# A change to a kernel

A Trainium2 kernel in raw Bass. Each change is traced through the code before it is run; then its result is given, and at the end why.

## The inputs

From the reference program:

~~~python
D_MODEL = 1024
BATCH = 1
SEQ = 512
DEPTH = 1
CHUNK = 64
Q_BLOCK = 128
MIX_WIDTH = D_MODEL
CONV_CH = MIX_WIDTH // 2
CONV_K = 31
N_HEADS = 8
V_HEAD_DIM = (MIX_WIDTH - CONV_CH) // N_HEADS
QK_NOPE_DIM = 64
QK_ROPE_DIM = 32
QK_HEAD_DIM = QK_NOPE_DIM + QK_ROPE_DIM
Q_LORA_RANK = D_MODEL // 4
KV_LORA_RANK = D_MODEL // 8
ROPE_THETA = 10000.0
IN_WIDTH = 2 * CONV_CH + Q_LORA_RANK + KV_LORA_RANK + QK_ROPE_DIM
N_GROUPS = 4
EXPERTS_PER_GROUP = 8
N_EXPERTS = N_GROUPS * EXPERTS_PER_GROUP
TOP_K = 2
D_EXPERT = D_MODEL // 4
EPS = 1e-6
DEPTH_2 = 2
HEAD_DIM = 64
SWA_Q_HEADS = 8
SWA_KV_HEADS = 2
SWA_G = SWA_Q_HEADS // SWA_KV_HEADS
DSA_Q_HEADS = 8
DSA_KV_HEADS = 1
DSA_G = DSA_Q_HEADS // DSA_KV_HEADS
IDX_HEADS = 8
IDX_DIM = 32
TOPK_MAX = 256
WINDOW = 128
BLOCK = 128
PLE_DIM = 256
MIX_WIDTH_2 = (SWA_Q_HEADS + DSA_Q_HEADS) * HEAD_DIM
D_FF = -(-(8 * D_MODEL) // (3 * 256)) * 256
DN_ALPHA = (2 * DEPTH_2) ** 0.25
DN_BETA = (8 * DEPTH_2) ** -0.25
NEG = -1e30
def setup_inputs(seed=0):
    out = dict(first_inputs(seed))
    for name, value in second_inputs(seed + 1).items():
        if name != "x":
            out[name + "_2"] = value
    return out
def setup_inputs(seed=0):
    import zlib
    import numpy as np
    out = dict(_drawn_inputs(seed))
    spreads = {}
    factors = {'b_ada': 4.89,
     'norm_mix': 8.0,
     'conv_b': 8.0,
     'conv_ln_g': 8.0,
     'conv_ln_b': 8.0,
     'q_a_norm': 8.0,
     'kv_a_norm': 8.0,
     'q_norm': 8.0,
     'k_norm': 8.0,
     'norm_ffn': 7.461,
     'b_group': 64.0,
     'b_expert': 8.0,
     'attn_sinks_2': 8.0,
     'idx_k_g_2': 64.0,
     'idx_k_b_2': 64.0}
    for name, (base, spread) in spreads.items():
        noise = np.random.default_rng([zlib.crc32(name.encode()), seed]).standard_normal(out[name].shape)
        drawn = base * np.exp(spread * noise) if base else spread * noise
        out[name] = __import__('jax').numpy.asarray(drawn.astype(out[name].dtype))
    for name, factor in factors.items():
        out[name] = (out[name] * factor).astype(out[name].dtype)
    return out
~~~

## The kernel

This version passes the check below. Parts that the changes do not touch are left out, as marked.

~~~python
from contextlib import ExitStack
import numpy as np
import concourse.bass as bass
from concourse import mybir
P = 128
F32, F32R, BF16, I32 = mybir.dt.float32, mybir.dt.float32r, mybir.dt.bfloat16, mybir.dt.int32
ALU = mybir.AluOpType
ACT = mybir.ActivationFunctionType
AX = mybir.AxisListType.X
S, D = 512, 1024
T, C8 = S // P, D // P
CONV, TAPS = 512, 31
# ... lines 13 to 23 left out
EPS, LN_EPS = 1e-6, 1e-5
NEG = -1e30
HD = 64
# ... lines 27 to 30 left out
LAYERS = 2
ALPHA = (2 * LAYERS) ** 0.25
# ... lines 33 to 50 left out
UNITS = [(kind, t, h) for kind, t in [("a", t) for t in WINDOWED[:-1]] + [("b", t) for t in WINDOWED] + [("a", 0)] for h in range(8)]
TURN_AT = {8 * (T - 1) - 5 + n: 9 + n for n in range(5)}
TAKEN = -3e38
PICKS = KTOP // 8
# ... lines 55 to 60 stand in the diff
    def __init__(self, before=None):
        self.before = before or [0] * 8
        self.uses = [0] * 8
        self.where = {}
        self.next = 0
    def take(self, key, bank=None, among=8):
        if bank is None:
            bank = self.next % among
            self.next = bank + 1
        self.where[key] = (bank, self.uses[bank])
        self.uses[bank] += 1
class Chain:
    def __init__(self, eng, sem):
        self.eng, self.sem, self.n = eng, sem, 0
    def mark(self, ins):
        ins.then_inc(self.sem, 1)
        self.n += 1
    def settle(self):
        self.eng.wait_ge(self.sem, self.n)
    def link(self, ins):
        self.mark(ins)
        self.settle()
# ... lines 83 to 85 left out
def plan_first():
# ... lines 87 to 106 left out
        for half in range(2):
# ... lines 108 to 120 left out
    for t in range(T):
        b.take(("o", t), bank=6 + t % 2)
# ... lines 123 to 132 left out
        for half in range(t == 0, 2):
# ... lines 134 to 148 left out
        for half in range(2):
# ... lines 150 to 181 left out
        for half in range(2):
# ... lines 183 to 189 left out
        for half in range(2):
            b.take(("pp", t, half))
    for half in range(2):
        b.take(("x1T", T - 1, half))
    for t in range(T):
        for half in range(2):
            b.take(("pg", t, half))
    for t in range(T):
        for half in range(2):
# ... lines 199 to 203 left out
    pe.matmul(ps, xh, wh, start=start, stop=False)
    pe.matmul(ps, xh, wl, start=False, stop=False)
    return pe.matmul(ps, xl, wh, start=False, stop=stop)
def build(nc, i, out, stop=None):
    ctx = ExitStack()
    with ctx:
        arena = ctx.enter_context(nc.sbuf_tensor("arena", [P, ARENA], F32))
# ... lines 211 to 218 left out
        def at(off, *shape, dt=F32):
            n = int(np.prod(shape))
            ap = arena[:, off:off + n]
            if dt == BF16:
                ap = arena[:, off:off + n // 2].bitcast(BF16)
            elif dt == I32:
                ap = ap.bitcast(I32)
            if len(shape) == 2:
                return ap.rearrange("p (a b) -> p a b", a=shape[0])
            if len(shape) == 3:
                return ap.rearrange("p (a b c) -> p a b c", a=shape[0], b=shape[1])
            if len(shape) == 4:
                return ap.rearrange("p (a b c d) -> p a b c d", a=shape[0], b=shape[1], c=shape[2])
            return ap
# ... lines 233 to 239 left out
        def sem(name):
            return ctx.enter_context(nc.semaphore(name))
        bank = [ctx.enter_context(nc.psum_tensor(f"bank{n}", [P, 512], F32)) for n in range(8)]
# ... lines 243 to 247 left out
        ident_b = new(P, dt=BF16)
        chunk_mask = new(P, dt=BF16)
# ... lines 250 to 255 left out
        half_neg = new(T)
# ... lines 257 to 301 left out
        bst = new(T, 2, 6)
        bag = new(T, 2)
        lrs = new(T)
# ... lines 305 to 309 left out
        X = new(T, D)
# ... lines 311 to 318 left out
        ADA = {0: (ada_ring, 0, 1), 1: (ada_ring, 0, 1), 2: (ada_h, 1, 1), 3: (ada_h, 1, 1), 4: (ada_ring, 0, 2), 5: (ada_ring, 0, 2),
# ... lines 320 to 361 left out
        H0 = cursor[0] - C8 * S - T * D
        Q = at(H0, T, NH, QK)
        rope_t = KT.rearrange("p h n -> p (h n)")[:, 0:4 * T * NH * 16].rearrange("p (k n) -> p k n", k=4)
        O = at(H0, T, NH * VD)
# ... lines 366 to 372 left out
        Yin = at(off, T, 2, D)
        XsT = at(off, C8, XCOLS)
        off += C8 * XCOLS
        XW_hi = [part(f"window_hi{n}", H0 + T * D + 2 * n * C8 * P, C8, P) for n in range(2)]
        XW_lo = [part(f"window_lo{n}", H0 + T * D + (2 * n + 1) * C8 * P, C8, P) for n in range(2)]
        AT = gate_a[:, 0:4 * P].rearrange("p (s c m) -> p s c m", s=2, c=2)
        Y = at(H0, 4, D)
        row_hot, slot_row_hot, slot_tile_hot = (at(H0 + T * D + n * 2 * T * P, 2 * T, P) for n in range(3))
# ... lines 381 to 397 left out
        OH = [route(T, NE) for _ in range(2)]
# ... lines 399 to 405 left out
        pre = [route(NE) for _ in range(2)]
# ... lines 407 to 443 left out
        gu_lo = [part("gate_up_lo0", offB + C8 * rest, 2, C8, P), part("gate_up_lo1", H0, 2, C8, P)]
        HT_hi = part("ht_hi", H0 + T * D, C8, S)
        a_hi = [part(f"product_hi{n}", H0 + 2 * D + n * S, S) for n in range(2)]
        a_lo = [part(f"product_lo{n}", H0 + 3 * D + n * S, S) for n in range(2)]
        o = offB + C8 * IN2
        w_o2 = at(o, C8, D)
        gu_hi = [part(f"gate_up_hi{n}", o + 4 * D + n * 2 * D, 2, C8, P) for n in range(2)]
# ... lines 451 to 456 stand in the diff
        HT_lo = part("ht_lo", o, C8, S)
        SF = at(o + C8 * S, 2, S)
        o += T * IN2
# ... lines 460 to 470 left out
        R = at(o + 5 * S, 2, S)
        rt = H.rearrange("p t n -> p (t n)").rearrange("p (k n) -> p k n", k=4)
        O2 = at(H0, 2, T, 512)
        PLB = H
        lnG, lnB = gate_a, gate_f
# ... lines 476 to 480 left out
        class Use:
            def __init__(self, banks):
                self.b = banks
            def begin(self, pe, key, i=0):
# ... lines 485 to 487 left out
                return bank[n]
            def full(self, ins, key):
                ins.then_inc(bank_full[self.b.where[key][0]], 1)
            def read(self, eng, key, i=0):
                n, u = self.b.where[key]
                eng.wait_ge(bank_full[n], self.b.before[n] + u + 1 + i * self.b.uses[n])
                return bank[n]
            def free(self, ins, key):
                ins.then_inc(bank_free[self.b.where[key][0]], 1)
# ... lines 497 to 504 left out
        u2 = Use(b2)
        class Sig:
            def __init__(self, name, per):
                self.sem, self.per, self.n = sem(name), per, 0
            def inc(self, ins):
                ins.then_inc(self.sem, 1)
                self.n += 1
            def wait(self, eng, layer, k):
                eng.wait_ge(self.sem, layer * self.per + k)
# ... lines 514 to 522 left out
        s_apart = sem("apart")
# ... lines 524 to 577 left out
        m_ya = sem("down_copied_a")
        m_yb = sem("down_copied_b")
        m_st = [sem(f"rows_moved{n}") for n in range(4)]
        GATHERED = 16
# ... lines 582 to 589 stand in the diff
        d_in2 = [sem(f"w_in2_loaded{n}") for n in range(len(IN_CUTS))]
        d_o2 = sem("w_o_loaded")
        d_pg = sem("w_pg_loaded")
        d_sm = sem("layer_small_loaded")
# ... lines 594 to 598 left out
        y_kst = Sig("key_stats", 1)
        y_krs = Sig("key_rstd", 1)
        y_rot = Sig("rotated", 6)
        s_w1 = sem("second_rows_weighted")
        y_ix = Sig("index_scores_added", 3 * IXH)
        y_sel = Sig("selected", 3)
        y_neg = Sig("negated_max2", 64)
        y_pv = Sig("values_weighted2", 56)
        y_sinkd = Sig("sink_differences", T)
        y_sinke = Sig("sink_exponentials", T)
        y_mst = Sig("ln1_stats", T)
# ... lines 610 to 617 stand in the diff
        y_glo = Sig("w_pg_low_parts", C8)
        y_dhi = Sig("down_high_parts", FC)
        y_dlo = Sig("down_low_parts", FC)
# ... lines 621 to 632 left out
        def apart(eng):
            eng.sem_inc(s_apart, 1)
# ... lines 635 to 643 left out
        def weighted2(eng, n, l):
# ... lines 645 to 647 left out
            else:
                y_pv.wait(eng, l, n - n // 8 + 1)
# ... lines 650 to 653 left out
        def _(sp):
            sp.dma_start(c_in, i["c"].rearrange("b (p c) -> (b p) c", c=C8)).then_inc(s_c, 16)
            def load_ada(j, n):
                dst, k, _ = ADA[j]
                sp.dma_start(dst, i["w_ada"][0, :, j * 512:(j + n) * 512].rearrange("(p c) n -> p c n", c=C8)).then_inc(s_ada[k], 16)
            load_ada(0, 2)
            for t in range(T):
                sp.dma_start(X[:, t], i["x"][0, t * P:(t + 1) * P]).then_inc(s_x, 16)
# ... lines 662 to 714 left out
                            refill(r * NE + it * 4 + s, it * 4 + s, it * 4 + s - 2, s)
            for s in range(2):
                sp.wait_ge(m_y, n_rounds * NE - 4 + s + 1 + M_CREDIT)
# ... lines 718 to 728 stand in the diff
                def load_in(j):
                    a, b = IN_CUTS[j]
                    sp.dma_start(w_in2[j], of("w_in_2").rearrange("a (p c) n -> (a p) c n", c=C8)[:, :, a:b]).then_inc(d_in2[j], 16)
                sp.wait_ge(b_free, l + 1)
                apart(sp)
                load_in(0)
                sp.dma_start(sinks, of("attn_sinks_2").rearrange("a n -> (a n)").partition_broadcast(P)).then_inc(d_sm, 16)
                sp.dma_start(ix_g, of("idx_k_g_2").rearrange("a n -> (a n)").partition_broadcast(P)).then_inc(d_sm, 16)
                sp.dma_start(ix_b, of("idx_k_b_2").rearrange("a n -> (a n)").partition_broadcast(P)).then_inc(d_sm, 16)
                sp.wait_ge(a_free, l + 1)
                apart(sp)
                for j in range(1, len(IN_CUTS)):
                    load_in(j)
                sp.wait_ge(layer_in, l * T + T)
                apart(sp)
                sp.dma_start(w_o2, of("w_o_2").rearrange("a (m p) n -> (a p) m n", p=P)).then_inc(d_o2, 16)
                u2.read(sp, TURNED[-1], l)
                apart(sp)
                sp.dma_start(lnG, of("ln1_g_2").rearrange("a n -> (a n)").partition_broadcast(P)).then_inc(d_ln1, 16)
                sp.dma_start(lnB, of("ln1_b_2").rearrange("a n -> (a n)").partition_broadcast(P)).then_inc(d_ln1, 16)
                u2.read(sp, ("oT", 0), l)
                apart(sp)
# ... lines 751 to 754 left out
                apart(sp)
# ... lines 756 to 761 left out
                y_x1.wait(sp, l, T)
                apart(sp)
                sp.dma_start(lnG, of("ln2_g_2").rearrange("a n -> (a n)").partition_broadcast(P)).then_inc(d_ln2, 16)
                sp.dma_start(lnB, of("ln2_b_2").rearrange("a n -> (a n)").partition_broadcast(P)).then_inc(d_ln2, 16)
                u2.read(sp, ("pg", T - 1, 1), l)
                apart(sp)
                for f in range(FC):
                    if f >= DN_SLOTS:
                        y_dlo.wait(sp, l, f - DN_SLOTS + 1)
                        apart(sp)
                    sp.dma_start(w_dn[:, f % DN_SLOTS], of("w_down_2").rearrange("a (f p) n -> f (a p) n", p=P)[f]).then_inc(d_dn[f % DN_SLOTS], 16)
            for t in range(T):
                sp.wait_ge(layer_in, LAYERS * T + t + 1)
                sp.dma_start(out[0, t * P:(t + 1) * P], X[:, t]).then_inc(s_out, 16)
            sp.wait_ge(s_out, 16 * T)
        small = [(columns, i["columns"]), (rows, i["rows"].partition_broadcast(P)),
# ... lines 778 to 780 left out
        def _(pool):
# ... lines 782 to 787 left out
            own.mark(pool.memset(chunk_mask, 0.0))
            own.mark(pool.memset(own_mask, 0.0))
            own.mark(pool.memset(prev_mask, 0.0))
            own.mark(pool.memset(half_neg, -0.5))
            own.mark(pool.memset(eps_col, EPS))
            own.mark(pool.memset(U[:, :, 0:PAD], 0.0))
            own.settle()
            own.mark(pool.affine_select(ident, ident, [[-1, P]], ALU.not_equal, 1.0, base=0, channel_multiplier=1))
            own.mark(pool.affine_select(before_me, before_me, [[1, P]], ALU.is_gt, 0.0, base=0, channel_multiplier=-1))
            own.mark(pool.memset(chunk_mask[0:CHUNK, CHUNK:P], NEG))
            own.mark(pool.affine_select(own_mask, own_mask, [[-1, P]], ALU.is_ge, NEG, base=0, channel_multiplier=1))
            own.mark(pool.affine_select(prev_mask, prev_mask, [[1, P]], ALU.is_gt, NEG, base=0, channel_multiplier=-1))
            own.settle()
            pool.tensor_copy(ident_b, ident).then_inc(s_const, 1)
            pool.wait_ge(s_ss, T)
            own.link(pool.tensor_scalar(rstd, ss, 1.0 / D, EPS, ALU.mult, ALU.add))
            pool.tensor_tensor(rstd, rstd, half_neg, ALU.pow).then_inc(s_rstd, 1)
            pool.wait_ge(s_win, 16)
            pool.dma_start(gate_a, i["b_ada"][0, 2 * D:3 * D].partition_broadcast(P), allow_slow_non_contiguous=True).then_inc(s_gates, 16)
            pool.dma_start(gate_f, i["b_ada"][0, 5 * D:6 * D].partition_broadcast(P), allow_slow_non_contiguous=True).then_inc(s_gates, 16)
# ... lines 808 to 810 left out
            own.settle()
            pool.tensor_tensor(r_q[:, 0], r_q[:, 0], half_neg, ALU.pow).then_inc(s_latr, 1)
            pool.tensor_tensor(r_q[:, 1], r_q[:, 1], half_neg, ALU.pow).then_inc(s_latr, 1)
# ... lines 814 to 821 left out
            own.settle()
# ... lines 823 to 826 left out
            pool.tensor_tensor(rstd, rstd, half_neg, ALU.pow).then_inc(s_rstd2, 1)
# ... lines 828 to 836 left out
            with pool.Fori(0, n_rounds) as r:
                with pool.Fori(0, NE // 4) as it:
                    own.restart()
                    for s in range(4):
# ... lines 841 to 845 left out
                        apart(pool)
                        pool.indirect_dma_start(expert_rows, bass.IndirectOffsetOnAxis(idx_now[:, s:s + 1], 0), Y[:, s], None,
                                                bounds_check=last_row, oob_is_err=False).then_inc(m_st[s], 16)
            own.settle()
            def rstd_of(t, ready, done):
                ready()
# ... lines 852 to 869 stand in the diff
            act.wait_ge(s_c, 16)
            act.activation(c_silu, c_in, ACT.Silu).then_inc(s_silu, 1)
            act.wait_ge(s_x, 16 * T)
            for t in range(T):
                act.activation(square_junk[t], X[:, t], ACT.Square, accum_out=ss[:, t:t + 1]).then_inc(s_ss, 1)
# ... lines 875 to 882 left out
            for c in range(0, C8, 2):
                ps = u1.read(act, ("hT", c))
                u1.free(act.activation(HT[:, c], ps[:], ACT.Identity, bias=mod[:, 0, c:c + 1],
                                       scale=mod[:, 1, c:c + 1]), ("hT", c))
# ... lines 887 to 894 left out
            for t in range(T):
# ... lines 896 to 900 left out
                act.activation(junk[:, 0:QR], LATB[:, t, 0:QR], ACT.Square, accum_out=ss_q[:, 0, t:t + 1]).then_inc(s_latss, 1)
                act.wait_ge(s_latss, 2 * t + 1)
                act.activation(junk[:, 0:KR], LATB[:, t, QR:QR + KR], ACT.Square, accum_out=ss_q[:, 1, t:t + 1]).then_inc(s_latss, 1)
# ... lines 904 to 938 left out
            for t in range(T):
                for h in range(NH):
# ... lines 941 to 945 left out
                    ins = act.activation(Pr[:, n % 3, 0:w], ps[:, 0:w], ACT.Exp, bias=nmx[:, t, h:h + 1],
                                         scale=hr[:, 0, t, h:h + 1], accum_out=lsum[:, t, h:h + 1])
# ... lines 948 to 954 left out
            for m in range(MC):
# ... lines 956 to 958 left out
                act.activation(stat[:, m % 2], DW[:, m], ACT.Square).then_inc(s_csq, 1)
            ps = u1.read(act, ("var",))
            u1.free(act.activation(stat[:, 0], ps[:], ACT.Sqrt, bias=eps_col[:, 0:1], scale=1.0 / CONV), ("var",))
            for m in range(MC):
                act.wait_ge(s_cnorm, m + 1)
                act.activation(mixT[:, m], DW[:, m], ACT.Silu, bias=cln_b[:, m:m + 1], scale=cln_g[:, m:m + 1]).then_inc(s_yconv, 1)
            for t in range(T):
                act.wait_ge(s_x1, t + 1)
                act.activation(H[:, t], X[:, t], ACT.Square, accum_out=ss[:, t:t + 1]).then_inc(s_ss2, 1)
            for c in range(0, C8, 2):
                ps = u1.read(act, ("h2T", c))
                u1.free(act.activation(HT[:, c], ps[:], ACT.Identity, bias=mod[:, 2, c:c + 1],
                                       scale=mod[:, 3, c:c + 1]), ("h2T", c))
# ... lines 972 to 985 left out
            for g in range(2):
                for c in range(0, C8, 2):
                    ps = u1.read(act, ("xsT", g, c))
                    u1.free(act.activation(XsT[:, c, g * S:(g + 1) * S], ps[:], ACT.Identity, bias=mod[:, 2, c:c + 1],
                                           scale=mod[:, 3, c:c + 1]), ("xsT", g, c))
            def silu(n, s):
                act.wait_ge(m_half, 2 * n + 2 + 2 * M_CREDIT)
                act.wait_ge(m_a, n - 2 + 1 + M_CREDIT)
                act.activation(SG[:, s % 2], bank[s % 2][:, 0:FE], ACT.Silu).then_inc(m_silu, 1)
            def copy_at(n, s):
                act.wait_ge(m_at, n + 1 + M_CREDIT)
                act.wait_ge(m_y, n - 2 + 1 + M_CREDIT)
                act.copy(AT[:, s % 2], bank[2 + s % 2][:, 0:2 * P].rearrange("p (c m) -> p c m", c=2)).then_inc(m_atc, 1)
            def copy_y(n, it, s):
                act.wait_ge(m_y, n + 1 + M_CREDIT)
                act.wait_ge(m_st[s], GATHERED + 16 * it)
                act.copy(Y[:, s, 512:], bank[5 + 2 * (s % 2)][:]).then_inc(m_yb, 1)
# ... lines 1003 to 1022 left out
                step(last * 4 + s, last, s, s < 2)
            copy_y(last * 4 + 3, last, 3)
            for t in range(T):
                act.wait_ge(s_yin[t], 16)
# ... lines 1027 to 1032 stand in the diff
                    a, b = IN_CUTS[j]
                    ps = u2.read(act, ("in", t, j), l)
                    u2.free(act.copy(PJ[:, t, a:b], ps[:, 0:b - a]), ("in", t, j))
                def take_turned(key, dst):
# ... lines 1037 to 1043 left out
                def split_x1(t):
                    for half in range(2):
                        ps = u2.read(act, ("x1T", t, half), l)
                        y_xhi.inc(act.copy(HT_hi[:, 4 * half:4 * half + 4, t * P:(t + 1) * P], ps[:].rearrange("p (c m) -> p c m", c=4)))
# ... lines 1048 to 1052 left out
                def ff_silu(it, s):
# ... lines 1054 to 1056 left out
                    act.activation(SF[:, s], bank[2 * s][:], ACT.Silu).then_inc(f_s, 1)
                def down_high(f):
                    down_loaded(act, f, l)
                    if f >= 2:
                        y_dn.wait(act, l, f - 2 + 1)
# ... lines 1062 to 1069 stand in the diff
                    take_turned(key, turned[key])
                n = 0
                for t in range(1, T):
                    for h in range(IXH):
                        if n >= 2:
                            y_ix.wait(act, l, n - 1)
# ... lines 1076 to 1095 left out
                for n, (kind, t, h) in enumerate(UNITS):
# ... lines 1097 to 1100 left out
                    y_neg.wait(act, l, n + 1)
# ... lines 1102 to 1104 left out
                    u2.free(act.activation(Pr2[:, n % 4, 0:w], ps[:, 0:w], ACT.Exp, bias=nmx2[:, kk, t, h:h + 1],
                                           scale=HD ** -0.5, accum_out=ls2[:, kk, t, h:h + 1]), ("s", kind, t, h))
# ... lines 1107 to 1111 left out
                    if kind == "a" and h == 7:
                        y_sinkd.wait(act, l, WINDOWED.index(t) + 1)
                        y_sinke.inc(act.activation(es2[:, t], es2[:, t], ACT.Exp))
# ... lines 1115 to 1120 left out
                apart(act)
                for c in range(C8):
                    y_ghi.inc(act.copy(pg_hi[:, c], w_pg[:, c]))
# ... lines 1124 to 1133 left out
                for t in range(T):
                    for half in range(2):
                        if n >= 2:
                            y_ple.wait(act, l, n - 1)
# ... lines 1138 to 1140 left out
                y_ple.wait(act, l, n)
                apart(act)
# ... lines 1143 to 1149 left out
                for f in range(2):
                    down_high(f)
                ff_silu(FC // 2 - 1, 1)
# ... lines 1153 to 1158 stand in the diff
            dve.wait_ge(s_silu, 1)
            dve.tensor_copy(c_wide, c_silu.unsqueeze(2).broadcast_to([P, C8, 32])).then_inc(s_cw, 1)
            dve.wait_ge(s_const, 1)
            own.link(dve.tensor_reduce(spare[:, 0:1], ident[:, 0::32], AX, ALU.add))
            dve.tensor_copy(four_rows, spare[:, 0:1].broadcast_to([P, P])).then_inc(s_four, 1)
# ... lines 1164 to 1166 left out
            def angles(cos, sin, blk, f0, n):
                for t in range(T):
                    own.mark(dve.tensor_scalar(sin[:, t], freqs[:, f0:f0 + n], pos[:, blk, t:t + 1], None, ALU.mult))
                own.settle()
# ... lines 1171 to 1181 left out
            own.settle()
# ... lines 1183 to 1187 left out
            for t in range(T):
                dve.tensor_scalar(H[:, t], X[:, t], rstd[:, t:t + 1], None, ALU.mult).then_inc(s_xhat, 1)
            def modulation(n, gain):
# ... lines 1191 to 1199 left out
                dve.tensor_tensor(mod[:, 2 * n + 1], mod[:, 2 * n + 1], gain, ALU.mult).then_inc(s_mod, 1)
# ... lines 1201 to 1206 left out
            def conv(m, k):
# ... lines 1208 to 1211 left out
                own.settle()
# ... lines 1213 to 1224 left out
            own.settle()
# ... lines 1226 to 1229 left out
            for n in range(3):
                ps = u1.read(dve, ("latT", n))
                gain = qa_g[:, n:n + 1] if n < 2 else kva_g
                u1.free(dve.tensor_scalar(latT[:, n], ps[:], gain, None, ALU.mult), ("latT", n))
            for k in range(EARLY_TAPS[MC], HEAD_TAPS):
                conv(k // TAPS, k % TAPS)
            own.settle()
            for t in range(T):
# ... lines 1238 to 1240 left out
                own.link(dve.tensor_copy(K[:, t, :, NOPE:], LATB[:, t, LAT - ROPE:].unsqueeze(1).broadcast_to([P, NH, ROPE])))
# ... lines 1242 to 1250 left out
            for n, B in enumerate((Q, K)):
                if n == 0:
                    for t in range(T):
                        own.mark(dve.tensor_tensor(Q[:, t, :, NOPE:], Q[:, t, :, NOPE:], qn_g[:, NOPE:].unsqueeze(1).broadcast_to([P, NH, ROPE]), ALU.mult))
                else:
                    for t in range(T):
                        own.mark(dve.tensor_tensor(K[:, t], K[:, t], hr[:, 1, t].unsqueeze(2).broadcast_to([P, NH, QK]), ALU.mult))
                    own.settle()
                    for t in range(T):
                        own.mark(dve.tensor_tensor(K[:, t], K[:, t], kn_g.unsqueeze(1).broadcast_to([P, NH, QK]), ALU.mult))
# ... lines 1261 to 1312 left out
            for t in range(T):
                if t:
                    dve.wait_ge(s_x1, t)
                for half in range(2):
                    cs = slice(512 * half, 512 * half + 512)
                    ps = u1.read(dve, ("mix", t, half))
                    u1.free(dve.tensor_tensor(xtmp[:, half], ps[:], gate_a[:, cs], ALU.mult), ("mix", t, half))
                for half in range(2):
                    cs = slice(512 * half, 512 * half + 512)
# ... lines 1322 to 1329 left out
            for t in range(T):
                dve.tensor_scalar(H[:, t], X[:, t], rstd[:, t:t + 1], None, ALU.mult).then_inc(s_xhat2, 1)
# ... lines 1332 to 1396 left out
            def mark(hot, x, n):
                own.mark(dve.tensor_tensor(hot, x.rearrange("p t k -> p (t k)").unsqueeze(2).broadcast_to([P, 2 * T, n]),
                                           column[:, 0:n].unsqueeze(1).broadcast_to([P, 2 * T, n]), ALU.is_equal))
            def valued(hot, x, n):
                own.settle()
                return dve.tensor_tensor(hot, hot, x.rearrange("p t k -> p (t k)").unsqueeze(2).broadcast_to([P, 2 * T, n]), ALU.mult)
# ... lines 1403 to 1419 left out
            own.settle()
# ... lines 1421 to 1457 left out
            def product(n, s):
                dve.wait_ge(m_silu, n + 1 + M_CREDIT)
                dve.wait_ge(m_at, n - 2 + 1 + M_CREDIT)
                dve.tensor_tensor(A[:, s % 2], SG[:, s % 2], bank[s % 2][:, FE:], ALU.mult).then_inc(m_a, 1)
            def copy_ya(n, it, s):
                dve.wait_ge(m_y, n + 1 + M_CREDIT)
                dve.wait_ge(m_st[s], GATHERED + 16 * it)
                dve.tensor_copy(Y[:, s, 0:512], bank[4 + 2 * (s % 2)][:]).then_inc(m_ya, 1)
# ... lines 1466 to 1486 left out
            own.settle()
            def stats(t):
                for half in range(2):
                    own.mark(dve.bn_stats(bst[:, t, half], X[:, t, 512 * half:512 * half + 512]))
                own.settle()
                return dve.bn_aggr(bag[:, t], bst[:, t])
            def normalise(t, gain, shift, rstd_ready):
# ... lines 1494 to 1509 stand in the diff
            with dve.Fori(0, LAYERS) as l:
                own.restart()
                dve.wait_ge(d_sm, 48 * (l + 1))
                own.mark(dve.tensor_scalar(nsinks, sinks, -1.0, None, ALU.mult))
                own.settle()
                def rotate(src, dst, cos, sin, heads, half, copies=1):
                    r = [rt[:, k, 0:T * heads * half].rearrange("p (t h d) -> p t h d", t=T, h=heads) for k in range(4)]
                    c, s_ = (x.unsqueeze(2).broadcast_to([P, T, heads, half]) for x in (cos, sin))
# ... lines 1518 to 1520 left out
                    own.settle()
# ... lines 1522 to 1526 left out
                    y_rot.inc(ins)
                    own.settle()
# ... lines 1529 to 1533 left out
                for t in range(T):
                    own.mark(dve.bn_stats(bst[:, t, 0], PJ[:, t, KI:KI + IXD]))
                own.settle()
                for t in range(T):
                    ins = dve.bn_aggr(bag[:, t], bst[:, t, 0:1])
                    if t < T - 1:
                        own.mark(ins)
                y_kst.inc(ins)
                own.settle()
                y_kst.wait(dve, l, 1)
# ... lines 1544 to 1546 left out
                y_rot.wait(dve, l, 1)
                y_krs.wait(dve, l, 1)
                for t in range(T):
                    own.mark(dve.tensor_scalar(PJ[:, t, KI:KI + IXD], PJ[:, t, KI:KI + IXD], bag[:, t, 0:1], lrs[:, t:t + 1], ALU.subtract, ALU.mult))
                own.settle()
                for p, op in ((ix_g, ALU.mult), (ix_b, ALU.add)):
                    own.link(dve.tensor_tensor(PJ[:, :, KI:KI + IXD], PJ[:, :, KI:KI + IXD], p.unsqueeze(1).broadcast_to([P, T, IXD]), op))
                rotate(heads_of(KI, 1, IXD), [KID[:, :, n:n + 1] for n in range(4)], c16, s16, 1, 16, copies=4)
                n = 0
                for t in range(1, T):
                    w = (t + 1) * P
                    for h in range(IXH):
# ... lines 1559 to 1562 left out
                        else:
                            y_ix.wait(dve, l, n)
                            ins = dve.scalar_tensor_tensor(acc, R[:, n % 2, 0:w], wi[:, t, h:h + 1], acc, ALU.mult, ALU.add)
                        y_ix.inc(ins)
                        n += 1
                    y_ix.wait(dve, l, n)
                    own.mark(dve.tensor_tensor(IX[:, t - 1, t * P:w], IX[:, t - 1, t * P:w], own_mask, ALU.add))
                own.settle()
                def pick(n):
# ... lines 1572 to 1575 left out
                    if k == PICKS - 1:
                        own.link(dve.tensor_scalar(sc, sc, TAKEN, -NEG, ALU.is_equal, ALU.mult))
                        y_sel.inc(dve.tensor_scalar(SELM[:, t, 0:(t + 2) * P], sc, NEG, None, ALU.add))
                y_rot.wait(dve, l, 2)
# ... lines 1580 to 1584 left out
                y_rot.wait(dve, l, 3)
# ... lines 1586 to 1589 left out
                y_rot.wait(dve, l, 4)
# ... lines 1591 to 1593 left out
                def row_max(n):
# ... lines 1595 to 1603 left out
                    y_neg.inc(ins)
                    if kind == "a" and h == 7:
                        y_neg.wait(dve, l, n + 1)
                        y_sinkd.inc(dve.tensor_tensor(es2[:, t], nmx2[:, 0, t], sinks, ALU.add))
                def take_o(kind, t):
                    kk = 0 if kind == "a" else 1
                    u2.evacuated(dve, ("s", kind, t, 7), l)
                    if kind == "a":
                        y_sinke.wait(dve, l, WINDOWED.index(t) + 1)
# ... lines 1613 to 1615 left out
                    u2.free(dve.tensor_tensor(O2[:, kk, t].rearrange("p (h d) -> p h d", d=HD), ps[:].rearrange("p (h d) -> p h d", d=HD),
                                              rl2[:, kk, t].unsqueeze(2).broadcast_to([P, 8, HD]), ALU.mult), ("o", kind, t))
                for n in range(len(UNITS) + 3):
                    if n < len(UNITS):
                        row_max(n)
                    if n == 5:
                        u2.all_evacuated(dve, [("in", t, 4) for t in range(T)], l)
                        y_rot.wait(dve, l, 5)
# ... lines 1624 to 1629 left out
                def split_x1(t):
                    for half in range(2):
                        ps = u2.read(dve, ("x1T", t, half), l)
                        y_xhi.wait(dve, l, 2 * t + half + 1)
# ... lines 1634 to 1639 left out
                def ff_product(it, s):
# ... lines 1641 to 1643 left out
                    dve.tensor_tensor(dst, SF[:, s], bank[2 * s + 1][:], ALU.mult).then_inc(f_a, 1)
                def down_low(f):
                    y_dhi.wait(dve, l, f + 1)
                    dve.tensor_tensor(dn_lo[f % 2], w_dn[:, f % DN_SLOTS], dn_hi[f % 2].bitcast(F32), ALU.subtract)
                    y_dlo.inc(dve.tensor_tensor(a_lo[f % 2], aT[:, f], a_hi[f % 2].bitcast(F32), ALU.subtract))
                dve.wait_ge(d_ln1, 32 * (l + 1))
                for t in range(T):
                    for half in range(2):
                        cs = slice(512 * half, 512 * half + 512)
                        ps = u2.read(dve, ("mix", t, half), l)
                        u2.free(dve.scalar_tensor_tensor(X[:, t, cs], X[:, t, cs], ALPHA, ps[:], ALU.mult, ALU.add), ("mix", t, half))
                    u2.all_evacuated(dve, [("mix", t, half) for half in range(2)], l)
                    y_mst.inc(stats(t))
                    y_mst.wait(dve, l, t + 1)
                    y_x1.inc(normalise(t, lnG, lnB, lambda: y_mrs.wait(dve, l, t + 1)))
                    if t:
                        split_x1(t - 1)
                    if t == T - 2:
                        for c in range(C8):
                            y_ghi.wait(dve, l, c + 1)
                            y_glo.inc(dve.tensor_tensor(pg_lo[:, c], w_pg[:, c], pg_hi[:, c].bitcast(F32), ALU.subtract))
# ... lines 1665 to 1667 left out
                for t in range(T):
                    for half in range(2):
                        u2.evacuated(dve, ("pg", t, half), l)
                        cs = slice(512 * half, 512 * half + 512)
                        y_ple.inc(dve.tensor_tensor(PLB[:, t, cs], PLB[:, t, cs], SF[:, n % 2], ALU.mult))
                        n += 1
                y_ple.wait(dve, l, n)
                for t in range(T):
                    own.mark(dve.scalar_tensor_tensor(X[:, t], X[:, t], ALPHA, PLB[:, t], ALU.mult, ALU.add))
                own.settle()
# ... lines 1678 to 1689 left out
                y_dlo.wait(dve, l, FC)
                dve.sem_inc(a_free, 1)
                own.settle()
                dve.wait_ge(d_ln2, 32 * (l + 1))
                for t in range(T):
# ... lines 1695 to 1705 stand in the diff
                ps = u1.begin(pe, ("ada", j))
                w, k, n = ADA[j]
                pe.wait_ge(s_ada[k], 16 * n)
# ... lines 1709 to 1784 left out
            def scores(n):
# ... lines 1786 to 1790 left out
                for _ in range(FILLERS):
                    pe.matmul(ps[:], ident_b, chunk_mask.unsqueeze(1).broadcast_to([P, 4, P]), start=True, stop=True)
                pe.matmul(ps[:, 0:w], QT[0:QK, h, t * P:w], KT[0:QK, h, 0:w], start=True, stop=False)
                u1.full(pe.matmul(ps[:, t * P:w], ident_b, chunk_mask, start=False, stop=True), ("s", t, h))
# ... lines 1795 to 1798 left out
            def values(n):
                t, h = divmod(n, NH)
                u1.evacuated(pe, ("pT", t, h))
                ps = u1.begin(pe, ("o", t)) if h == 0 else bank[u1.b.where[("o", t)][0]]
# ... lines 1803 to 1898 left out
            def gate_up(n, it, s):
                pe.wait_ge(m_xw, n + 1 + M_CREDIT)
                pe.wait_ge(m_a, n - 2 + 1 + M_CREDIT)
                for half in range(2):
                    pe.wait_ge(m_wlo, 2 * n + half + 1 + 2 * M_CREDIT)
                    for c in range(4 * half, 4 * half + 4):
                        ins = split_product(pe, bank[s % 2][:], (XW_hi[s % 2][:, c], XW_lo[s % 2][:, c]),
                                            (ring_hi[half][:, :, c % 4], ring_lo[s][:, :, c]), c == 0, c == C8 - 1)
                    ins.then_inc(m_half, 1)
            def turn_a(n, s):
                pe.wait_ge(m_a, n + 1 + M_CREDIT)
                pe.wait_ge(m_atc, n - 2 + 1 + M_CREDIT)
                for c in range(2):
                    ins = pe.transpose(bank[2 + s % 2][:, c * P:(c + 1) * P], A[:, s % 2, c::2], ident)
                ins.then_inc(m_at, 1)
            def down(n, it, s):
# ... lines 1915 to 1918 left out
                for half in range(2):
                    for c in range(2):
                        ins = pe.matmul(bank[4 + 2 * (s % 2) + half][:], AT[:, s % 2, c], ring_d[s % 2][:, c, 512 * half:512 * half + 512],
# ... lines 1922 to 1939 left out
                turn_a(last * 4 + s + 1, s + 1)
            down(last * 4 + 3, last, 3)
            pe.wait_ge(m_y, n_rounds * NE + M_CREDIT)
# ... lines 1943 to 1948 stand in the diff
                    for n, x in enumerate(pieces):
                        ins = pe.transpose(ps[0:x.shape[-1], n * P:(n + 1) * P], x, ident)
                    u2.full(ins, key)
                def tile(kind, t):
                    for half in range(2):
                        turn2((kind, t, half), [X[:, t, c::C8] for c in range(4 * half, 4 * half + 4)])
# ... lines 1955 to 1961 left out
                for t in range(T):
                    pe.wait_ge(layer_in, l * T + t + 1)
# ... lines 1964 to 1973 left out
                def turn_heads(keys):
                    for kind, j in keys:
                        order, piece = source[kind]
                        y_rot.wait(pe, l, order)
# ... lines 1978 to 1995 left out
                def scores(pair):
                    for n in pair:
# ... lines 1998 to 2002 left out
                        if kind == "b" and t and h == 0:
                            y_sel.wait(pe, l, t)
# ... lines 2005 to 2011 left out
                    for n in pair:
                        kind, t, h = UNITS[n]
                        w = width(n)
                        ps = bank[b2.where[("s", kind, t, h)][0]]
                        if kind == "b" and t:
                            ins = pe.matmul(ps[:, 0:w], ident_b, SELM[:, t - 1, 0:w], start=False, stop=True)
                        else:
                            if t:
                                pe.matmul(ps[:, 0:P], ident_b, prev_mask, start=False, stop=False)
                            ins = pe.matmul(ps[:, w - P:w], ident_b, own_mask, start=False, stop=True)
# ... lines 2022 to 2029 left out
                def values(n):
# ... lines 2031 to 2033 left out
                    ps = u2.begin(pe, ("o", kind, t), l) if h == 0 else bank[b2.where[("o", kind, t)][0]]
# ... lines 2035 to 2040 left out
                    else:
                        y_pv.inc(ins)
# ... lines 2043 to 2060 left out
                for t in range(T):
# ... lines 2062 to 2066 left out
                    if t:
                        y_x1.wait(pe, l, t)
# ... lines 2069 to 2079 left out
                y_x1.wait(pe, l, T)
                tile("x1T", T - 1)
                y_glo.wait(pe, l, C8)
                u2.all_evacuated(pe, [("x1T", t, half) for t in range(T) for half in range(2)], l)
                for t in range(T):
                    for half in range(2):
                        ps = u2.begin(pe, ("pg", t, half), l)
                        for c in range(C8):
                            ts, cs = slice(t * P, (t + 1) * P), slice(512 * half, 512 * half + 512)
# ... lines 2089 to 2104 left out
                pe.sem_inc(b_free, 1)
                for f in range(FC):
                    y_dlo.wait(pe, l, f + 1)
                    for t in range(T):
                        for half in range(2):
                            key = ("dn", t, half)
                            ps = u2.begin(pe, key, l) if f == 0 else bank[b2.where[key][0]]
                            ts, cs = slice(t * P, (t + 1) * P), slice(512 * half, 512 * half + 512)
# ... lines 2113 to 2131 left out
    ins = {k: nc.dram_tensor(k, a.shape, mybir.dt.from_np(a.dtype), kind="ExternalInput").ap() for k, a in arrays.items()}
# ... lines 2133 to 2135 left out
~~~

## The check

Each version is built for the chip and then run in the instruction-level simulator with its race detector on. The run must end, and the outputs must be finite and agree with the reference within bounds. A version can fail by a data race, a semaphore race, a deadlock, NaN or inf, wrong values, a read of memory that it has not written, or a refusal by the build. The simulator fills memory that was never written with NaN and refuses most reads of bytes that still belong to an earlier tile.

## Change 1, to the kernel above

~~~diff
--- before.py
+++ after.py
@@ -55,6 +55,7 @@
 EARLY_TAPS = (0, 15, 30, 46, 82)
 HEAD_TAPS = 87
 FILLERS = 2
+WARM = 20
 PICKS_A, PICKS_B, PICKS_C = 24, 26, 27
 PICK_AT = [n for n in range(6, 38) if n % 3]
 class Banks:
@@ -451,6 +452,8 @@
         dn_hi1, dn_lo1 = part("down_hi1", o + 4 * D, D), part("down_lo1", o + 5 * D, D)
         lnin_g = at(o, D)
         lnin_b = at(o + D, D)
+        square_out = at(o + 2 * D, 2, D)
+        centred = [at(H0 + n * D, D) for n in range(2)]
         gu = [part(f"gate_up_whole{n}", o + n * 2 * D, 2, C8, P, dt=F32) for n in range(2)]
         o += C8 * D
         PJ = at(o, T, IN2)
@@ -582,8 +585,8 @@
         s_yin = [sem(f"expert_rows_loaded{n}") for n in range(T)]
         s_x2 = sem("x2_done")
         s_lnin = sem("ln_in_loaded")
-        s_mean = sem("ln_in_stats")
-        s_lnr = sem("ln_in_rstd")
+        s_mean = sem("layer_input_means")
+        s_lnr = sem("layer_input_rstd")
         a_free = sem("region_a_free")
         b_free = sem("region_b_free")
         layer_in = sem("layer_input_ready")
@@ -610,8 +613,7 @@
         y_mrs = Sig("ln1_rstd", T)
         y_x1 = Sig("ln1_done", T)
         y_ple = Sig("ple_done", 2 * T)
-        y_est = Sig("ln2_stats", T)
-        y_ers = Sig("ln2_rstd", T)
+        s_var = sem("layer_input_squares")
         y_dn = Sig("down_chunk_used", FC - 1)
         y_xhi = Sig("x1_high_parts", 2 * T)
         y_ghi = Sig("w_pg_high_parts", C8)
@@ -718,11 +720,12 @@
                 load_down(NE - 2 + s, s)
             for n in range(4):
                 sp.wait_ge(m_st[n], GATHERED + 16 * (NE // 4) * n_rounds)
+            sp.wait_ge(b_free, 1)
             for t in range(T):
                 sp.dma_start(Yin[:, t], expert_rows[2 * t * P:2 * (t + 1) * P].rearrange("(p k) n -> p k n", k=2)).then_inc(s_yin[t], 16)
-            sp.wait_ge(b_free, 1)
-            sp.dma_start(lnin_g, i["ln_in_g_2"].partition_broadcast(P)).then_inc(s_lnin, 16)
-            sp.dma_start(lnin_b, i["ln_in_b_2"].partition_broadcast(P)).then_inc(s_lnin, 16)
+                if t == 0:
+                    sp.dma_start(lnin_g, i["ln_in_g_2"].partition_broadcast(P)).then_inc(s_lnin, 16)
+                    sp.dma_start(lnin_b, i["ln_in_b_2"].partition_broadcast(P)).then_inc(s_lnin, 16)
             with sp.Fori(0, LAYERS) as l:
                 def of(name):
                     return i[name][bass.ds(l, 1)]
@@ -852,18 +855,24 @@
                 apart(pool)
                 own.link(pool.tensor_scalar(lrs[:, t:t + 1], bag[:, t, 1:2], LN_EPS, None, ALU.add))
                 done(pool.tensor_tensor(lrs[:, t:t + 1], lrs[:, t:t + 1], half_neg[:, 0:1], ALU.pow))
-            for t in range(T):
-                rstd_of(t, lambda: pool.wait_ge(s_mean, t + 1), lambda ins: ins.then_inc(s_lnr, 1))
+            def input_rstd(t, l):
+                pool.wait_ge(s_var, l * T + t + 1)
+                apart(pool)
+                own.link(pool.tensor_scalar(lrs[:, t:t + 1], bag[:, t, 1:2], 1.0 / D, LN_EPS, ALU.mult, ALU.add))
+                pool.tensor_tensor(lrs[:, t:t + 1], lrs[:, t:t + 1], half_neg[:, 0:1], ALU.pow).then_inc(s_lnr, 1)
             with pool.Fori(0, LAYERS) as l:
                 own.restart()
+                for t in range(T):
+                    input_rstd(t, l)
                 y_kst.wait(pool, l, 1)
                 apart(pool)
                 own.link(pool.tensor_scalar(lrs, bag[:, :, 1], LN_EPS, None, ALU.add))
                 y_krs.inc(pool.tensor_tensor(lrs, lrs, half_neg, ALU.pow))
                 for t in range(T):
                     rstd_of(t, lambda: y_mst.wait(pool, l, t + 1), y_mrs.inc)
-                for t in range(T):
-                    rstd_of(t, lambda: y_est.wait(pool, l, t + 1), y_ers.inc)
+            own.settle()
+            for t in range(T):
+                input_rstd(t, LAYERS)
         @block.scalar
         def _(act):
             own = Chain(act, link_act)
@@ -1027,6 +1036,11 @@
                 act.activation(Yin[:, t, 1], Yin[:, t, 1], ACT.Copy, scale=wts[:, t, 1:2]).then_inc(s_w1, 1)
             act.sem_inc(f_s, CREDIT)
             act.sem_inc(f_hi, CREDIT)
+            def squares(t, l):
+                act.wait_ge(s_mean, l * T + t + 1)
+                if t >= 2:
+                    act.wait_ge(s_var, l * T + t - 1)
+                act.activation(square_out[:, t % 2], X[:, t], ACT.Square, bias=bag[:, t, 0:1], accum_out=bag[:, t, 1:2]).then_inc(s_var, 1)
             with act.Fori(0, LAYERS) as l:
                 own.restart()
                 def take_in(t, j):
@@ -1062,8 +1076,12 @@
                     act.copy(dn_hi[f % 2], w_dn[:, f % DN_SLOTS])
                     act.wait_ge(f_a, l * FC + f + 1 + CREDIT)
                     y_dhi.inc(act.copy(a_hi[f % 2], aT[:, f]))
+                squares(0, l)
+                squares(1, l)
                 for t in range(T):
                     take_tile("xT", t)
+                    if t + 2 < T:
+                        squares(t + 2, l)
                     take_in(t, 0)
                     take_in(t, 1)
                 for key in TURNED[:3]:
@@ -1153,6 +1171,8 @@
                 for f in range(2, FC):
                     down_high(f)
                 own.settle()
+            for t in range(T):
+                squares(t, LAYERS)
         @block.vector
         def _(dve):
             own = Chain(dve, link_dve)
@@ -1494,16 +1514,27 @@
                 own.link(dve.scalar_tensor_tensor(X[:, t], X[:, t], bag[:, t, 0:1], gain, ALU.subtract, ALU.mult))
                 rstd_ready()
                 return dve.scalar_tensor_tensor(X[:, t], X[:, t], lrs[:, t:t + 1], shift, ALU.mult, ALU.add)
+            def centre(t, l, scratch, gain):
+                own.settle()
+                dve.tensor_scalar(bag[:, t, 0:1], bst[:, t, 0, 0:1], bst[:, t, 0, 1:2], -1.0 / D, ALU.add, ALU.mult).then_inc(s_mean, 1)
+                dve.wait_ge(s_mean, l * T + t + 1)
+                own.link(dve.scalar_tensor_tensor(scratch, X[:, t], bag[:, t, 0:1], gain, ALU.add, ALU.mult))
+            def scale(t, l, scratch, shift):
+                dve.wait_ge(s_lnr, l * T + t + 1)
+                dve.scalar_tensor_tensor(X[:, t], scratch, lrs[:, t:t + 1], shift, ALU.mult, ALU.add).then_inc(layer_in, 1)
+            own.mark(dve.memset(bst[:, :, 0, 1:2], 0.0))
             for t in range(T):
                 dve.wait_ge(s_yin[t], 16)
                 dve.wait_ge(s_w1, t + 1)
                 own.link(dve.scalar_tensor_tensor(Yin[:, t, 0], Yin[:, t, 0], wts[:, t, 0:1], Yin[:, t, 1], ALU.mult, ALU.add))
                 own.link(dve.tensor_tensor(Yin[:, t, 0], Yin[:, t, 0], gate_f, ALU.mult))
-                own.link(dve.tensor_tensor(X[:, t], X[:, t], Yin[:, t, 0], ALU.add))
-                stats(t).then_inc(s_mean, 1)
-                dve.wait_ge(s_mean, t + 1)
-                dve.wait_ge(s_lnin, 32)
-                normalise(t, lnin_g, lnin_b, lambda: dve.wait_ge(s_lnr, t + 1)).then_inc(layer_in, 1)
+                own.mark(dve.scalar_tensor_tensor(X[:, t], X[:, t], 1.0, Yin[:, t, 0], ALU.mult, ALU.add, accum_out=bst[:, t, 0, 0:1]))
+                if t == 0:
+                    dve.wait_ge(s_lnin, 32)
+                centre(t, 0, Yin[:, t, 0], lnin_g)
+                if t:
+                    scale(t - 1, 0, Yin[:, t - 1, 0], lnin_b)
+            scale(T - 1, 0, Yin[:, T - 1, 0], lnin_b)
             dve.sem_inc(f_a, CREDIT)
             dve.sem_inc(f_lo, CREDIT)
             own.settle()
@@ -1695,11 +1726,13 @@
                     for half in range(2):
                         cs = slice(512 * half, 512 * half + 512)
                         ps = u2.read(dve, ("dn", t, half), l)
-                        u2.free(dve.tensor_tensor(X[:, t, cs], X[:, t, cs], ps[:], ALU.add), ("dn", t, half))
+                        u2.free(dve.scalar_tensor_tensor(X[:, t, cs], X[:, t, cs], 1.0, ps[:], ALU.mult, ALU.add,
+                                                         accum_out=bst[:, t, 0, half:half + 1]), ("dn", t, half))
                     u2.all_evacuated(dve, [("dn", t, half) for half in range(2)], l)
-                    y_est.inc(stats(t))
-                    y_est.wait(dve, l, t + 1)
-                    normalise(t, lnG, lnB, lambda: y_ers.wait(dve, l, t + 1)).then_inc(layer_in, 1)
+                    centre(t, l + 1, centred[t % 2], lnG)
+                    if t:
+                        scale(t - 1, l + 1, centred[(t - 1) % 2], lnB)
+                scale(T - 1, l + 1, centred[(T - 1) % 2], lnB)
         @block.tensor
         def _(pe):
             def ada(j):
@@ -1943,6 +1976,9 @@
             pe.sem_inc(b_free, 1)
             pe.sem_inc(a_free, 1)
             pe.sem_inc(f_g, CREDIT)
+            pe.wait_ge(s_w1, 1)
+            for _ in range(WARM):
+                pe.matmul(bank[0][:], ident_b, chunk_mask.unsqueeze(1).broadcast_to([P, 4, P]), start=True, stop=True)
             with pe.Fori(0, LAYERS) as l:
                 def turn2(key, pieces):
                     ps = u2.begin(pe, key, l)
~~~

### Trace

1. Hunks in order.
- `WARM = 20`: a constant.
- `square_out` at `o + 2 * D`, 2 by D; `centred[n]` at `H0 + n * D`.
- `s_mean`, `s_lnr` renamed; `y_est`, `y_ers` removed; `s_var` added.
- SP: `b_free` wait moved ahead of the `Yin` loads; `lnin_g`, `lnin_b` loaded after `Yin[:, 0]`.
- Pool: `input_rstd` at each layer's start and after the loop; the old input and ln2 `rstd_of` calls go.
- ACT: `squares(t, l)` writes `square_out` and `bag[:, t, 1:2]`.
- DVE: `centre`, `scale`, a memset of `bst[:, :, 0, 1:2]`, sums taken through `accum_out`.
- PE: 20 matmuls into `bank[0]` behind `s_w1 >= 1`.

2. Arithmetic. `centre` forms (a + b) * (-1/D), minus the mean. Squares take `Square(X + bias)` summed into `bag[:, t, 1:2]`. Pool forms (sum * 1/D + LN_EPS)^-0.5. DVE gives (X - mean) * gain * rstd + shift, the old normalisation. On input the whole row's sum is in column 0 and column 1 is the memset zero. At a layer's end `half:half+1` fills columns 0 and 1. `bn_stats` later overwrites column 1, but the layer end rewrites both before use. The values agree.

3. Operands. The new `scalar_tensor_tensor` has one PSUM input, `ps[:]`, with X in SBUF, within the one-PSUM-input limit of the Trainium skill's PSUM page. `bias` and `accum_out` are [P, 1] columns. Pool touches only SBUF. These are legal.

4. Is each same-engine DVE read settled? On input the sum is `own.mark`ed and `centre` begins with `own.settle()`, which covers the memset too. At a layer's end `u2.all_evacuated` waits for the frees attached to the accumulating instructions. `bag[:, t, 0:1]` is awaited through `s_mean >= l*T+t+1`; the scratch write is `own.link`ed. No stale read remains.

5. X between engines: ACT reads `X[:, t]` after `s_mean`; DVE overwrites it in `scale` after `s_lnr`, which Pool raises after `s_var`, which follows the ACT read. `bag` and `lrs` follow the same chain. For l = 1, t = 0 the counts are `s_mean` 5, `s_var` 5, `s_lnr` 5; after the loop they are 9 to 12. Each semaphore has one incrementing engine, so no count can be met by another source. `lrs` under ln1 was last read by DVE before `y_x1`, long before `dn`. The layer's full-width `lrs` write waits for `y_kst`, which follows the projections and hence the tiles' `layer_in`.

6. `square_out` slots: `squares(2)` waits `s_var >= l*T+1`, `squares(3)` waits `l*T+2`, so the slot's previous write is done. Does its memory collide? It covers o+2D to o+4D, inside `w_o2` and on `gu[1]`. SP loads `w_o2` only after `layer_in >= l*T + T`, and the fourth `scale` implies all four squares. `gu[1]` belongs to the gate/up products, which precede the down phase. The last down chunk reads `dn_hi1` at o+4D and `dn_lo1` at o+5D, beside and not on it. For layer 0 `s_mean` follows `s_yin`, which now follows SP's `b_free` wait, so region B is free.

7. `centred` spans H0 to H0+2D. While DVE handles tile 0, PE may still multiply chunk f = 21 for later tiles (D_FF = 2816, FC = 22). 21 is odd: `a_hi[1]` and `a_lo[1]` lie at H0+2D+S and H0+3D+S, `dn_hi1` and `dn_lo1` at o. Slot 0's down buffers are defined on lines left out, but chunk 20 is finished: the TensorE page of the Trainium skill has matmuls complete in program order, and `dn` is full only at the last chunk. `gu_lo1` at H0 is older still; `PLB` was read before an `own.settle()`.

8. `centred[0]` is rewritten at t = 2; its reader `scale(0)` is not awaited directly. Between them lie DVE frees awaited by `all_evacuated` and `s_mean` on later DVE instructions. VectorE is strict FIFO, and the kernel already publishes the unmarked `dn_lo` write through the following instruction's `y_dlo`. The later wait therefore covers the read.

9. `Yin[:, t, 0]` now lives until `scale(t)`, longer than before. Its death still precedes `layer_in` t+1, as earlier. The `w_in2` loads depend on `a_free`, not on Yin, so the longer life crosses no printed new gate. Whether `Yin` could reach o+2D rests on unseen offsets.

10. Does moving `b_free` deadlock? PE increments `b_free` and `a_free` before `pe.wait_ge(s_w1, 1)`. SP then loads, ACT weights, and `s_w1` rises. `s_lnin` needs only SP's first iteration. No cycle appears here.

11. Is there a cycle through ACT at a layer start? `scale(2)` needs `squares(2)`, which ACT issues after `take_tile("xT", 0)`. That needs PE's tile 0 and `layer_in` from `scale(0)`, which DVE runs at t = 1 with only `squares(0)`. Banks still held by `dn` are all freed first: DVE reads dn(3) and centres tile 3 before it waits in `scale(2)`; `scale(1)` needs only `squares(1)`. `scale(3)` needs `squares(3)`, after `take_tile("xT", 1)` and `take_in(0, 0..1)`; tile 1's `layer_in` comes from `scale(1)`. PE's bank order there is left out, but the evacuations ahead are ACT's own, and input weights come from SP on `a_free`, raised before DVE's final loop. The waits unwind.

12. Pool waits for four `s_var` counts before `y_kst`, matching the data order. After its loop `own.settle()` holds the last iteration's count. The loop body ends on a link, so the next `own.restart()` finds nothing outstanding.

13. WARM: bank 0's last expert use was read by `silu` and `product`; PE had waited for `m_a` in `turn_a`. `ident_b` and `chunk_mask` are constants, and -1e30 stays finite. No one reads the result, and the following PE writes are in order. Nothing follows from it.

14. Forecast: no fault is found in the printed lines. The riskiest new access is `centred` over H0 while PE still runs chunk 21; the odd slot's placement at `o + 4 * D` and `H0 + 2 * D + n * S` closes it. Residual doubt lies in unseen offsets and bank order. A pass is expected.

Verdict before the run: it passes the check (chance of passing: 80 in 100).

### Result

The version passed the check. It also gave the right result on a Trainium2 chip.

## Why change 1 passed

A near version failed with a data race:

~~~text
RaceCondition: Single-core race (core 0)
WRITE(arena) without proper synchronization with prior op WRITE(arena) which is Activation instruction #337, but this WRITE is only synchronized with Activation instructions through #334.
Prior Instruction I-1725 : ACT Activation wait:S[layer_input_means]>=R[Activation_tmp_1722] out=[dt.float32@arena_set+32000:[[53200, 128], [1, 1024]], dt.float32@arena_set+1633:[[53200, 128], [1, 1]]] in=[dt.float32@arena_set+4032:[[53200, 128], [1, 1024]], dt.float32@arena_set+1632:[[53200, 128], [1, 1]], 1, 0] func=ActivationFunctionType.Square  update:S[layer_input_squares]++1
[cut]
~~~

From that version to this one:

~~~diff
--- before.py
+++ after.py
@@ -453,5 +453,5 @@
         lnin_g = at(o, D)
         lnin_b = at(o + D, D)
-        square_out = at(o + 2 * D, D)
+        square_out = at(o + 2 * D, 2, D)
         centred = [at(H0 + n * D, D) for n in range(2)]
         gu = [part(f"gate_up_whole{n}", o + n * 2 * D, 2, C8, P, dt=F32) for n in range(2)]
@@ -1039,5 +1039,7 @@
             def squares(t, l):
                 act.wait_ge(s_mean, l * T + t + 1)
-                act.activation(square_out, X[:, t], ACT.Square, bias=bag[:, t, 0:1], accum_out=bag[:, t, 1:2]).then_inc(s_var, 1)
+                if t >= 2:
+                    act.wait_ge(s_var, l * T + t - 1)
+                act.activation(square_out[:, t % 2], X[:, t], ACT.Square, bias=bag[:, t, 0:1], accum_out=bag[:, t, 1:2]).then_inc(s_var, 1)
             with act.Fori(0, LAYERS) as l:
                 own.restart()
~~~

The place most likely to break was ACT's scratch for the squares. `squares(0, l)` and `squares(1, l)` run back to back, and `squares(2, l)` and `squares(3, l)` follow. Each writes an output that nobody reads; only the `accum_out` column matters.

The near version used one `square_out` of D columns and no wait on `s_var`. Its message names a `Square` writing 1024 columns at arena offset 32000 as the prior write. A later write was ordered only through Activation #334, not #337. The second instruction is cut off. It is likely the next `squares`, since only the scratch's shape and a `s_var` wait differ.

Here `square_out[:, t % 2]` gives tiles 0 and 1 separate halves. `act.wait_ge(s_var, l * T + t - 1)` makes tile 2 wait for l·4+1 and tile 3 for l·4+2, the completions of tiles 0 and 1. Across layers, `centre(0, l + 1)` comes after `scale(T - 1, l)`. That waited for Pool's `s_lnr`, which follows all of the layer's `s_var` counts.

The rule follows from the message and the repair together: two writes of the same bytes by one engine other than PE still need a completion wait or an explicit drain. The near version on a chip: not run.

The trace in hindsight. Step 6 decided it: its waits l·T+1 and l·T+2 are exact. It does not name the reuse across layers; step 5's chain closes that.

Step 9 is false in "The `w_in2` loads depend on `a_free`": `load_in(0)` waits for `b_free`. Step 11's "input weights come from SP on `a_free`" has the same slip; `b_free` is also raised earlier. Step 7's "`dn_hi1` and `dn_lo1` at o" should be o+4D and o+5D, as step 6 has it. Step 12's "The loop body ends on a link" is also inexact: Pool's loop body ends on the `pow` that raises `y_mrs`, and the link before it is only the last entry of `own`; its conclusion about `own.restart()` stands.

Step 14 ranks `centred` as riskiest; the near run failed on the scratch of the squares. Steps 7, 9 and 11 rested partly on unseen offsets or bank order, and step 2 assumed what `accum_out` sums. The pass settles these for this check.

To carry over. When a change adds a discarded full-size output to repeated instructions on one engine other than PE, check that each reuse of that scratch comes after a wait for the completion of its previous write or an explicit drain, within a loop trip and from one trip to the next.
